# A change to a kernel

A Trainium2 kernel in raw Bass. Each change is traced through the code before it is run; then its result is given, and at the end why.

## The inputs

From the reference program:

~~~python
D_MODEL = 1024
BATCH = 1
SEQ = 512
DEPTH = 1
DEC_BATCH = 1
DEC_SEQ = 32
PAST_LEN = 256
CHUNK = 64
D_CONV = D_MODEL // 2
CONV_A_W = 3
D_SSD = D_MODEL // 2
SSD_HEAD_DIM = 64
SSD_HEADS = D_SSD // SSD_HEAD_DIM
SSD_GROUPS = 2
SSD_HPG = SSD_HEADS // SSD_GROUPS
SSD_STATE = 128
SSD_CONV_W = 4
XBC_DIM = D_SSD + 2 * SSD_GROUPS * SSD_STATE
IN_SIZES = (D_CONV, D_CONV, D_CONV, D_SSD, XBC_DIM, SSD_HEADS)
IN_DIM = sum(IN_SIZES)
D_MIX = D_CONV + D_SSD
N_MEM = 256
MEM_HEADS = 4
MEM_HEAD_DIM = D_MODEL // MEM_HEADS
D_ATT = MEM_HEADS * MEM_HEAD_DIM
PEER_HEADS = 8
N_KEYS = 128
N_EXPERTS = N_KEYS * N_KEYS
PEER_TOPK = 16
PEER_DK = 256
PEER_DK_HALF = PEER_DK // 2
PEER_BLOCK = 128
EPS = 1e-6
kernel_name = "hybrid_stream_conv_ssd_peer_step"
~~~

The reference program's inputs, by name, type and shape:

~~~text
x_prompt: float32 [1, 512, 1024]
x_sample: float32 [1, 32, 1024]
mem_prompt: float32 [1, 256, 1024]
cache_conv_a: float32 [1, 1, 2, 512]
cache_conv_ssd: float32 [1, 1, 3, 1024]
state_ssd: float32 [1, 1, 8, 64, 128]
cache_mem_k: float32 [1, 1, 256, 4, 256]
cache_mem_v: float32 [1, 1, 256, 4, 256]
ln_mix_w: float32 [1, 1024]
w_in: float32 [1, 1024, 3080]
conv_a_w: float32 [1, 3, 512]
conv_s_w: float32 [1, 4, 1024]
conv_s_b: float32 [1, 1024]
dt_bias: float32 [1, 8]
a_log: float32 [1, 8]
d_skip: float32 [1, 8]
ssd_norm_w: float32 [1, 512]
w_out: float32 [1, 1024, 1024]
ln_mem_w: float32 [1, 1024]
mem_norm_w: float32 [1, 1024]
w_mq: float32 [1, 1024, 1024]
w_mk: float32 [1, 1024, 1024]
w_mv: float32 [1, 1024, 1024]
w_mo: float32 [1, 1024, 1024]
ln_ffn_w: float32 [1, 1024]
w_pq: float32 [1, 1024, 2048]
sub_keys: float32 [1, 8, 2, 128, 128]
u_tab: float32 [1, 16384, 1024]
v_tab: float32 [1, 16384, 1024]
final_norm_w: float32 [1024]
~~~

## The kernel

This version passes the check below. Parts that the changes do not touch are left out, as marked.

~~~python
from contextlib import ExitStack
import numpy as np
import concourse.bass as bass
from concourse import mybir
ALU = mybir.AluOpType
ACT = mybir.ActivationFunctionType
AXX = mybir.AxisListType.X
F32 = mybir.dt.float32
U32 = mybir.dt.uint32
P = 128
D = 1024
DC = D // P
SEQ, SAM = 512, 32
NT = 5
NP = SEQ // P
# ... lines 16 to 18 left out
PH, NK, TOPK = 8, 128, 16
EPS = 1e-6
NEG = -3.0e38
NB = 8
BW = 256
NW = 3
# ... lines 25 to 35 stand in the diff
TG = [[0, 1], [2, 3, 4]]
ORDER = TG[0] + TG[1]
NG = [2 * P, 2 * P + SAM]
DENSE = [1, 2]
def rows(t):
    return P if t < NP else SAM
# ... lines 42 to 45 left out
def dense(g):
# ... lines 47 to 86 left out
    if g == 0:
        s += [("norm", 0, t) for t in TG[1]]
    early = TG[1] if g else [0]
    for m in range(16):
        s += [("pq", g, m)]
        if m % 4 == 0 and m:
            s += [("sc", t, m // 4 - 1) for t in early]
    s += [("sc", t, 3) for t in early]
    if g == 0:
# ... lines 96 to 104 stand in the diff
    if x[0] == "g":
        return ROW_US * (1 if x[1] == 0 or x[2] == 0 else 3 if x[2] == 1 else 2)
    if x[0] == "turn" and x[1] == 2:
        return 0.0
    return DVE_US.get(x[0], 0.0)
def rt(t, h):
    return [("rt", t, h, k) for k in range(4)]
def soft(t):
    return [("sme", t), ("smd", t)]
def merged(a, b):
    s, na, nb = [], 0, 0
    while na < len(a) or nb < len(b):
        if nb == len(b) or na < len(a) and nb * len(a) >= na * len(b):
            s.append(a[na])
            na += 1
        else:
# ... lines 121 to 132 stand in the diff
    lead = work.index(("sc", 0, 0)) + 1
    out, work = work[:lead], work[lead:] + dense(1)
    slots = []
    for i in range(GSTEPS):
        for k in range(TOPK):
            slots += [("g", i, k)]
            slots += [("leave", 0)] * (i == PH + 1 and k == 1) + [("leave", 3)] * (i == 2 * PH + 1 and k == 1)
# ... lines 140 to 194 stand in the diff
    out += extra + [("fold",), ("leave", NP), ("final", NP)]
    for t in DENSE:
        out += [("close", t), ("leave", t), ("final", t)]
    return out
PLAN = plan()
def jobs_of(seg):
    k = seg[0]
    if k == "const":
        return [("sm", "D"), ("hi", "D")]
    if k == "turn":
        return [(("xt", seg[1], seg[2], q), "A" if seg[1] == 2 else "D") for q in range(2)]
    if k == "memn":
        return [(("mt", seg[1], q), "D") for q in range(2)]
    if k == "in":
        _, g, b, m = seg
        return [(seg, "D" if b == "v" or (g == 0 and b[0] == "x" and m % 2) else "A")]
    if k in ("z", "kv", "q", "sk", "pq", "ho"):
        return [(seg, "A")]
# ... lines 213 to 218 stand in the diff
    if k == "s1":
        return [(("tx", seg[1]), "A"), (("tb", seg[1]), "A"), (("ac", seg[1]), "D"), (("cb", seg[1]), "D")]
    if k == "s2":
        return [(("ab", seg[1], 0), "A"), (("ab", seg[1], 1), "A")]
    if k == "s3":
        return [(("yo", seg[1]), "D"), (("yd", seg[1]), "D"), (("st", seg[1]), "D")]
    if k == "s4":
# ... lines 226 to 234 left out
ORD = {}
for _own in "AD":
    for _i, _k in enumerate(k for k, o in JOBS if o == _own):
        ORD[_k] = _i
ROOTS = [s for s in PLAN if s[0] in ("norm", "memn", "s4", "leave")]
# ... lines 240 to 244 left out
BLOCKS = []
# ... lines 246 to 268 left out
def build_program(nc, a, o):
    ctx = ExitStack()
    with ctx:
        def sb(name, shape, dt=F32):
            return ctx.enter_context(nc.sbuf_tensor(name, shape, dt))
        def sem(name):
            return ctx.enter_context(nc.semaphore(name))
# ... lines 276 to 280 left out
        iota = sb("iota", [P, P])
# ... lines 282 to 291 left out
        M = sb("M", [P, 33224])
        PT_ = sb("PEER", [P, 5960])
        PSB = ctx.enter_context(nc.psum_tensor("PSB", [P, 8, 512], F32))
        def cut(mem, off, *shape):
            n = int(np.prod(shape))
            v = mem[:, off:off + n]
            if len(shape) == 2:
                v = v.rearrange("p (a b) -> p a b", a=shape[0])
            if len(shape) == 3:
                v = v.rearrange("p (a b c) -> p a b c", a=shape[0], b=shape[1])
            return v
# ... lines 303 to 305 left out
        SMT, WDT, OC = EARLY[:, 704:704 + SM_ROWS], cut(EARLY, 816, DC, HS), EARLY[:, 880:944]
        E3, EX, HX, HU = EARLY[:, 944:968], EARLY[:, 968:992], cut(EARLY, 992, 8, 3), cut(EARLY, 1016, 4, 2)
        RING, SCO, ARO = 6144, 14336, 18432
        def ar(off, *shape):
            return cut(M, ARO + off, *shape)
        WB = cut(M, 0, NW, DC, BW)
        UBLK = cut(M, 0, SR, DC, P)
# ... lines 313 to 321 stand in the diff
        HO = ar(0, 2, 512)
        GB = ar(1168, 4, LG[1])
        XB = ar(2328, 8, LX[1])
        YBT = ar(4680, 4, NG[1])
        ZS = ar(5832, 3, 512)
        XTK = ar(7368, HS, HP)
        CT = ar(7368, 2, LX[1])
# ... lines 329 to 343 left out
        PR = ar(12488, MH, NMEM)
        PT = ar(13512, 8, P)
        QTg = [ar(0, DC, n) for n in NG]
        KB = [ar(0, 2, D), ar(2048, 2, D)]
        VV = ar(4096, 2, 2, D)
        KTB = ar(8192, 2, DC, NMEM)
        QPg = [ar(0, 16, n) for n in NG]
# ... lines 351 to 356 stand in the diff
            v = PT_[:, g_[0]:g_[0] + n]
            g_[0] += n
            if u:
                v = v.bitcast(U32)
            if len(shape) == 2:
                v = v.rearrange("p (a b) -> p a b", a=shape[0])
            if len(shape) == 3:
                v = v.rearrange("p (a b c) -> p a b c", a=shape[0], b=shape[1])
            return v
# ... lines 366 to 368 left out
        CO = COF.rearrange("p (a b) -> p a b", a=TOPK)
        CO2 = take_(256)
        CV, CP = take_(TOPK), take_(TOPK, u=True)
        CA = take_(2, TOPK, u=True)
        EQ, EQS = take_(2, TOPK, TOPK), take_(2, TOPK)
        SCS = take_(2, 256)
        I12 = take_(2, 2, P)
# ... lines 376 to 389 stand in the diff
        ev = {"A": sem("act_drained"), "D": sem("dve_drained")}
        act_step, dve_step = sem("act_step"), sem("dve_step")
        root_done = sem("root_done")
        xs_done = sem("xs_done")
        conv_done, silu_done, kept = sem("conv_done"), sem("silu_done"), sem("kept")
        oc_done, outs = sem("oc_done"), sem("outs")
        sp_nx, sp_e, sp_u, sp_l, ea_done, dta_done = map(sem, "sp_nx sp_e sp_u sp_l ea_done dta_done".split())
        da_done, dec_done, ex_done, le_done, m_done, xdt_done, xdd_done, hst_done, y_done = map(
            sem, "da_done dec_done ex_done le_done m_done xdt_done xdd_done hst_done y_done".split())
        ya_done, mx_done, p_done = map(sem, "ya_done mx_done p_done".split())
        topk_step, topk_done, lg_done, exps_done, gates_step, gates_done = map(
            sem, "topk_step topk_done lg_done exps_done gates_step gates_done".split())
        relaid_x, relaid_s = sem("relaid_x"), sem("relaid_s")
        ua_in, va_in = [sem(f"ua_in{r}") for r in range(RR)], [sem(f"va_in{r}") for r in range(RR)]
        u_used, v_added, gelu_done, w_done = map(sem, "u_used v_added gelu_done w_done".split())
        ublk_in, vblk_in = [sem(f"ublk_in{r}") for r in range(SR)], [sem(f"vblk_in{r}") for r in range(SR)]
# ... lines 406 to 411 stand in the diff
            return slice(s0 + (gap if t == NP else 0), s0 + (gap if t == NP else 0) + rows(t))
        def segs(g, hist):
            first = (slice(0, 256), slice(hist, hist + 256))
            if g == 0:
                return [first]
            s0 = 256 + {0: 2, 2: 4, 3: 6}[hist]
            return [first, (slice(256, 256 + SAM), slice(s0, s0 + SAM))]
        def wait_job(eng, key):
            eng.wait_ge(pe_done, SEQN[key] + 1)
        def wait_drained(eng, key):
            eng.wait_ge(ev[OWNER[key]], ORD[key] + 1)
        def bank_of(key):
            return PSB[:, SEQN[key] % NB, :]
        def bc(ap, shape):
            return ap.broadcast_to(shape)
        def ring_in(eng, arrived, i, s):
            eng.wait_ge(arrived[s % RR], 16 * (i * (TOPK // RR) + s // RR + 1))
        def softs_before(t):
            return SOFTS.index(t)
        def wait_routed(eng, t):
            eng.wait_ge(topk_done, routed_up_to(t))
        def score_at(t, b):
# ... lines 434 to 446 stand in the diff
            xp = a["x_prompt"].rearrange("b (t p) d -> (b t) p d", p=P)
            sp.dma_start(X[:, 0, :], xp[0]).then_inc(x_in[0], 16)
            load_block(sp, 0)
            for name, r, pat in (("ln_mix_w", SM_MIX, "l (c p) -> (l c) p"), ("mem_norm_w", SM_MEMN, "l (c p) -> (l c) p"),
# ... lines 451 to 464 left out
            for i in range(NW, len(BLOCKS)):
                name, col, key = BLOCKS[i]
                if i == BLOCK_AT[("w_in", 1536, 0)]:
                    for t in range(2, NP):
                        sp.dma_start(X[:, t, :], xp[t]).then_inc(x_in[t], 16)
                    sp.dma_start(X[0:SAM, NP, :], a["x_sample"].rearrange("b p d -> (b p) d")).then_inc(x_in[NP], 16)
                    sp.dma_start(GAIN[:, :], a["ln_ffn_w"].broadcast_to([P, D])).then_inc(gain_in, 16)
                if i == BLOCK_AT[("w_mq", 2 * BW, 0)]:
                    wait_drained(sp, ("kv", 0, 3, 1))
                    sp.dma_start(o["mk"].rearrange("l b (t p) h d -> p (l b t) (h d)", p=P), K0).then_inc(outs, 16)
                    wait_drained(sp, ("kv", 1, 3, 1))
                    sp.dma_start(o["mv"].rearrange("l b (t p) h d -> p (l b t) (h d)", p=P), V0).then_inc(outs, 16)
                if i == BLOCK_AT[("w_mq", 2 * BW, 1)]:
                    wait_drained(sp, ("oc",))
                    for dst, r, k in (("ca_p", 0, 8), ("ca_s", 8, 8), ("cs_p", 16, 24), ("cs_s", 40, 24)):
                        sp.dma_start(o[dst].rearrange("l b k (c p) -> (l b k c) p", p=P), OCT[r:r + k, :]).then_inc(outs, 16)
                    for j, dst in enumerate(("st_p", "st_s")):
                        wait_drained(sp, ("ho", j))
                        sp.dma_start(o[dst].rearrange("l b (x h) p n -> (h p) (l b x) n", h=2),
# ... lines 484 to 493 stand in the diff
                            wait_job(sp, ("o", 0, 3, 1))
                        else:
                            wait_drained(sp, ("ot", NP, 1))
                        sp.dma_start(SK, a["sub_keys"].rearrange("l h s k d -> k (l h s) d")).then_inc(sk_in, 16)
# ... lines 498 to 503 left out
                if b >= SR:
                    sp.wait_ge(lk_done, b - SR + 1)
                sp.dma_start(UBLK[:, b % SR], ublocks[b]).then_inc(ublk_in[b % SR], 16)
            def v_block(b):
# ... lines 508 to 513 stand in the diff
                sp.dma_start(dst, X[0:rows(t), t, :]).then_inc(y_out, 16)
            sp.wait_ge(xs_done, SCALED.index(("norm", 2, NP)) + 1)
            for q in range(1, 4):
                sp.dma_start(XN[q * SAM:(q + 1) * SAM, NP, :], XN[0:SAM, NP, :]).then_inc(relaid_x, 16)
# ... lines 518 to 526 left out
            wait_drained(sp, ("sc", NP, 3))
            for q in range(4):
                sp.dma_start(SCS[q * SAM:(q + 1) * SAM, :, :].rearrange("p h k -> p (h k)"),
                             score_at(NP, q)).then_inc(relaid_s, 16)
            for seg in PLAN:
                if seg[0] == "lk" and seg[1] + SR < NBLK:
# ... lines 533 to 538 stand in the diff
                if seg == ("vd", Y0_READY + 4):
                    leave(0)
            for t in FINALS[1:]:
                leave(t)
# ... lines 543 to 594 left out
        def _(pe):
            def open_job(key):
                n = SEQN[key]
                if n >= NB:
                    wait_drained(pe, JOBS[n - NB][0])
                return bank_of(key)
            def done(ins):
                ins.then_inc(pe_done, 1)
# ... lines 603 to 622 left out
            def turn(ph, t):
                pe.wait_ge(xs_done, SCALED.index(("norm", ph, t)) + 1)
# ... lines 625 to 632 left out
            def memn(t):
                pe.wait_ge(xs_done, SCALED.index(("memn", t)) + 1)
                for q in range(2):
                    transposes(("mt", t, q), [MEM[:, t, (4 * q + c) * P:(4 * q + c + 1) * P] for c in range(4)])
            def in_(g, b, m):
                if b == "gc" and m == 0:
                    wait_drained(pe, ("xt", 0, TG[g][-1], 1))
                col = {"gc": 512, "v": 1024, "gb": 0, "x0": 2048, "x1": 2560}[b]
# ... lines 641 to 655 left out
            def kv(k, q, mt):
                token_major(("kv", k, q, mt), use_block(("w_mk", "w_mv")[k], BW * q, 0), P, lambda c: MT[:, c, mt * P:(mt + 1) * P])
            def kt(g, st, q):
                if q == 0:
# ... lines 660 to 666 stand in the diff
                if t == TG[group(t)][0]:
                    pe.wait_ge(silu_done, 8 * (group(t) + 1))
                    pe.wait_ge(dta_done, group(t) + 1)
                n, g = rows(t), group(t)
                cs, lt = loc(t, 3), TG[g].index(t)
                b = open_job(("tx", t))
# ... lines 673 to 693 left out
            def s3(t):
# ... lines 695 to 719 left out
            def s4(t):
                pe.wait_ge(xs_done, SCALED.index(("s4", t)) + 1)
                transposes(("yt", t), [Y[0:rows(t), 2 * c:2 * c + 2, :] for c in range(4)])
            def ho(k):
                wait_drained(pe, ("st", NP - 1 + k))
# ... lines 725 to 735 left out
            def a1(t):
                g, n, st = group(t), rows(t), int(t == NP)
                if t == TG[g][0]:
                    wait_drained(pe, ("q", g, 7))
                    wait_drained(pe, ("kt", g, g, 3))
                kt_ = KT0 if g == 0 else KTB[:, st]
                for hp in range(2):
# ... lines 743 to 748 left out
                    done(last)
            def a2(t):
                g, n, st = group(t), rows(t), int(t == NP)
                v = V0 if g == 0 else VV[:, st]
                pe.wait_ge(p_done, pos(t) + 1)
                for q in range(2):
                    transposes(("pt", t, q), [PR[0:n, 2 * q + h, mc * P:(mc + 1) * P] for h in range(2) for mc in range(2)])
# ... lines 756 to 761 stand in the diff
                        h = (4 * q + c) // 2
                        for mc in range(2):
                            last = pe.matmul(b[:, c * P:c * P + n], v[:, mc, (4 * q + c) * P:(4 * q + c + 1) * P],
                                             PT[:, 2 * h + mc, 0:n], start=(mc == 0), stop=(mc == 1))
                    done(last)
# ... lines 767 to 770 left out
            def sk(g, q):
                pe.wait_ge(sk_in, 16 * (g + 1))
                transposes(("sk", g, q), [SK[:, 4 * q + j, :] for j in range(4)])
            def pq(g, m):
# ... lines 775 to 777 left out
            def sc(t, b4):
                g, n = group(t), rows(t)
                if b4 == 0:
                    wait_drained(pe, ("sk", g, 3))
                wait_drained(pe, ("pq", g, 4 * b4 + 3))
# ... lines 783 to 787 left out
            nbank = [0]
            def small_bank():
                n = nbank[0]
                nbank[0] += 1
                if n >= 2:
                    pe.wait_ge(g_out, n - 1)
                return PSB[:, 6 + n % 2, :]
            settled = []
            def settle():
                if not settled:
                    for key, _ in JOBS[-NB:]:
                        wait_drained(pe, key)
                    settled.append(True)
            def tt(t):
# ... lines 802 to 804 left out
                if t == 1:
                    transposes(("tt", 1), parts)
                    return
                settle()
                pe.wait_ge(g_out, nbank[0])
# ... lines 810 to 828 stand in the diff
                if b == 0:
                    pe.wait_ge(xd_done, 2)
                if b >= 2:
                    pe.wait_ge(h_done, b - 1)
                pe.wait_ge(ublk_in[b % SR], 16 * (b // SR + 1))
                for c in range(DC):
                    last = pe.matmul(PSB[:, 4 + b % 2, 0:2 * P], UBLK[:, b % SR, c, :], XN[:, 1:3, c * P:(c + 1) * P], start=(c == 0), stop=(c == DC - 1))
                last.then_inc(lk_done, 1)
            def vd(b):
                pe.wait_ge(vblk_in[b % SR], 16 * (b // SR + 1))
                pe.wait_ge(wr_done, b + 1)
# ... lines 840 to 844 left out
            def fold():
                pe.wait_ge(v_added, GSTEPS * TOPK)
                pe.wait_ge(g_out, nbank[0])
# ... lines 848 to 857 left out
        def _(act):
            def begin(key):
                wait_job(act, key)
                return bank_of(key)
            def drained(ins):
                ins.then_inc(ev["A"], 1)
# ... lines 864 to 868 left out
            def root_mean_square(key, junk, x, n, width):
                col = ROOTS.index(key)
                link(act.activation(junk, x, ACT.Square, scale=width ** -0.5, accum_out=SS[0:n, col:col + 1]))
                act.activation(SS[0:n, col:col + 1], SS[0:n, col:col + 1], ACT.Sqrt, bias=EPSC[0:n, :]).then_inc(root_done, 1)
            def norm(ph, t):
# ... lines 874 to 879 left out
            def turn(ph, t):
                n, g = rows(t), group(t)
                if ph == 2:
                    for q in range(2):
                        b = begin(("xt", 2, t, q)).rearrange("p (c m) -> p c m", c=4)
                        drained(act.copy(XTg[g][:, 4 * q:4 * q + 4, loc(t)], b[:, :, 0:n]))
# ... lines 886 to 889 left out
            def in_(g, b, m):
                if OWNER[("in", g, b, m)] == "D":
                    return
                dst, base, hist = {"gc": (U, 0, 2), "gb": (GB, 0, 0), "x0": (XB, 0, 3), "x1": (XB, 4, 3)}[b]
# ... lines 894 to 896 left out
                drained(last)
# ... lines 898 to 910 left out
            def z(g, q, t):
                b = begin(("z", g, q, t))
                drained(act.activation(ZS[0:rows(t), TG[g].index(t), q * BW:(q + 1) * BW], b[0:rows(t), 0:BW], ACT.Silu))
            def kv(k, q, mt):
                b = begin(("kv", k, q, mt))
                drained(act.copy((K0, V0)[k][:, mt, q * BW:(q + 1) * BW], b[:, 0:BW]))
            def s1(t):
# ... lines 918 to 921 left out
                drained(act.copy(XTK[0:n], b[0:n, :].rearrange("p (h q) -> p h q", h=HS)))
                b = begin(("tb", t))
                drained(act.copy(BT[0:n, :], b[0:n, 0:256]))
            def s2(t):
                n = rows(t)
                wait_drained(act, ("ac", t))
                for k in range(2):
# ... lines 929 to 933 left out
                    drained(last)
                act.wait_ge(ev["A"], ORD[("ab", t, 1)] + 1)
# ... lines 936 to 938 left out
            def s4(t):
# ... lines 940 to 942 left out
            def ho(k):
                if k == 0:
                    act.wait_ge(ya_done, 8)
                drained(act.copy(HO[:, k, :], begin(("ho", k))))
            def kt(g, st, q):
                if g == 1:
                    b = begin(("kt", g, st, q)).rearrange("p (c m) -> p c m", c=2)
                    drained(act.copy(KTB[:, st, 2 * q:2 * q + 2, :], b))
            def q_(g, m):
                if g == 1 and m == 0:
                    wait_job(act, ("kt", 1, 1, 3))
                drained(act.copy(QTg[g][:, m, :], begin(("q", g, m))[:, 0:NG[g]]))
            def keep_x(t):
# ... lines 956 to 958 left out
                act.copy(XN[:, t, :].rearrange("p (c n) -> p c n", c=DC), XTg[g][:, :, loc(t)]).then_inc(xd_done, 1)
            def a1(t):
# ... lines 961 to 963 left out
                for hp in range(2):
# ... lines 965 to 971 left out
                    drained(last)
            def a2(t):
                g, n = group(t), rows(t)
                for q in range(2):
                    b = begin(("pt", t, q)).rearrange("p (c m) -> p c m", c=4)
                    drained(act.copy(PT[:, 4 * q:4 * q + 4, 0:n], b[:, :, 0:n]))
                for q in range(2):
                    b = begin(("ot", t, q)).rearrange("p (c m) -> p c m", c=4)
                    drained(act.copy(QTg[g][:, 4 * q:4 * q + 4, loc(t)], b[:, :, 0:n]))
            def sk(g, q):
                b = begin(("sk", g, q))
                drained(act.copy(SKT[:, 4 * q:4 * q + 4, :], b.rearrange("p (c m) -> p c m", c=4)))
# ... lines 984 to 991 stand in the diff
                    act.wait_ge(outs, 16 * 8)
                b = begin(("sc", t, b4))
                drained(act.copy(score_at(t, b4), b[0:rows(t), :]))
            def soft_exp(t):
                act.wait_ge(lg_done, routed_up_to(t))
                gate = GATES[:, :, :] if t == NP else GATE[:, t, :, :]
                act.activation(gate, gate, ACT.Exp).then_inc(exps_done, 1)
            def gelu(i):
                par = i % 2
                act.wait_ge(u_used, (i + 1) * TOPK)
                act.activation(GH[:, par, :], HID[:, par, :], ACT.Gelu).then_inc(gelu_done, 1)
            def lk(b):
                if b == 0:
                    wait_job(act, ("pq", 1, 15))
                    act.wait_ge(xd_done, 2)
                act.wait_ge(lk_done, b + 1)
# ... lines 1008 to 1027 stand in the diff
                    act.wait_ge(closed, DENSE.index(t) + 2)
                elif t < NP:
                    act.wait_ge(v_added, (step_of(t, PH - 1) + 1) * TOPK)
                else:
# ... lines 1032 to 1041 left out
        def _(dve):
            def begin(key):
                wait_job(dve, key)
                return bank_of(key)
            def drained(ins):
                ins.then_inc(ev["D"], 1)
# ... lines 1048 to 1052 left out
            def inv_rms(key, n):
                col = ROOTS.index(key)
                dve.wait_ge(root_done, col + 1)
                link(dve.reciprocal(RS[0:n, col:col + 1], SS[0:n, col:col + 1]))
                return RS[0:n, col:col + 1]
            def scaled_drain(key, dst, col, n):
                b = begin(key).rearrange("p (c m) -> p c m", c=4)[:, :, 0:n]
                drained(dve.tensor_tensor(dst, b, bc(SMT[:, col:col + 4].unsqueeze(2), [P, 4, n]), ALU.mult))
            def const():
                b = begin("sm")
                drained(dve.tensor_copy(SMT[:, :], b[:, 0:SM_ROWS]))
                dve.wait_ge(ev["D"], 1)
                b = begin("hi")
                drained(dve.tensor_copy(HST[:, 1, :], b))
                dve.memset(HST[:, 0, :], 0.0).then_inc(hst_done, 1)
            def norm(ph, t):
                n, g = rows(t), group(t)
                rs = inv_rms(("norm", ph, t), n)
                if ph == 2:
                    dve.wait_ge(gain_in, 16)
                    dve.scalar_tensor_tensor(out=XN[0:n, t, :], in0=X[0:n, t, :], scalar=rs, in1=GAIN[0:n, :],
                                             op0=ALU.mult, op1=ALU.mult).then_inc(xs_done, 1)
                    return
                dve.tensor_scalar(XN[0:n, t, :], X[0:n, t, :], rs, None, ALU.mult).then_inc(xs_done, 1)
# ... lines 1077 to 1082 left out
            def memn(t):
                rs = inv_rms(("memn", t), P)
                dve.tensor_scalar(MEM[:, t, :], MEM[:, t, :], rs, None, ALU.mult).then_inc(xs_done, 1)
                for q in range(2):
                    scaled_drain(("mt", t, q), MT[:, 4 * q:4 * q + 4, t * P:(t + 1) * P], SM_MEMN + 4 * q, P)
            def in_(g, b, m):
                if b == "gc" and m == 0:
                    dve.wait_ge(const_ok, 2)
                    if g == 1:
                        dve.wait_ge(kept, 3)
                        wait_job(dve, ("sc", 1, 3))
# ... lines 1094 to 1102 left out
                if b == "v":
# ... lines 1104 to 1107 left out
                    drained(last)
# ... lines 1109 to 1112 left out
                drained(last)
# ... lines 1114 to 1116 left out
            def keep(g, b):
# ... lines 1118 to 1124 left out
                for j, first in ((0 if b == "u" else 16, 256), (8 if b == "u" else 40, 256 + SAM + nk)):
                    dst = OC[:, j:j + nk * width].rearrange("p (k c) -> p c k", k=nk)[:, s1_, :]
# ... lines 1127 to 1131 left out
            def ca(g, c):
                if c == 0:
                    wait_block(g, "gb")
# ... lines 1135 to 1140 left out
                dve.tensor_tensor(GB[:, c, 0:ln], GB[:, c, 0:ln], acc, ALU.mult).then_inc(ya_done, 1)
                dve.wait_ge(ya_done, 4 * g + c + 1)
            def cs(g, c):
# ... lines 1144 to 1156 left out
                dve.scalar_tensor_tensor(out=acc, in0=XB[:, c, 3:3 + ln], scalar=w(3), in1=acc, op0=ALU.mult, op1=ALU.add).then_inc(conv_done, 1)
            def dt(g):
# ... lines 1159 to 1165 left out
                drained(dve.tensor_tensor(DTV[:, 0, 0:2 * HS].rearrange("p (t h) -> p t h", h=HS),
                                          b[:, 0:2 * HS].rearrange("p (t h) -> p t h", h=HS),
                                          bc(VB[:, 0:HS].unsqueeze(1), [P, 2, HS]), ALU.add))
                dve.wait_ge(ev["D"], ORD[("dt", g)] + 1)
                dve.scalar_tensor_tensor(out=r(1), in0=r(0), scalar=-1.0, in1=r(0), op0=ALU.mult, op1=ALU.min).then_inc(sp_nx, 1)
                dve.wait_ge(sp_e, g + 1)
                dve.tensor_scalar(r(3), r(2), 1.0, None, ALU.add).then_inc(sp_u, 1)
# ... lines 1173 to 1190 left out
            def kt(g, st, q):
# ... lines 1192 to 1218 left out
            def s3(t):
# ... lines 1220 to 1222 left out
                dve.tensor_tensor(T1[0:n], b[0:n], bc(EX[0:n, 0:HS].unsqueeze(2), [n, HS, HP]), ALU.mult).then_inc(ev["D"], 1)
# ... lines 1224 to 1226 left out
                dve.tensor_tensor(T1[0:n], T1[0:n], b[0:n], ALU.add).then_inc(ev["D"], 1)
# ... lines 1228 to 1231 left out
                dve.tensor_tensor(HST[:, st, :], HST[:, st, :], b, ALU.add).then_inc(ev["D"], 1)
                link(dve.tensor_tensor(Y[0:n], Y[0:n], T1[0:n], ALU.add))
                dve.tensor_tensor(Y[0:n], Y[0:n], ZS[0:n, lt, :].rearrange("p (h q) -> p h q", h=HS), ALU.mult).then_inc(y_done, 1)
            def s4(t):
# ... lines 1236 to 1238 left out
                dve.tensor_scalar(Y[0:n], Y[0:n], rs, None, ALU.mult).then_inc(xs_done, 1)
                scaled_drain(("yt", t), YBT[:, :, loc(t)], SM_SSD, n)
            def residual(kind):
                def add(g, q, t):
# ... lines 1243 to 1245 left out
                    drained(dve.tensor_tensor(xs, b[0:n, 0:BW], xs, ALU.add))
                return add
            def a1(t):
                n, o4 = rows(t), (pos(t) % 2) * MH
                for hp in range(2):
# ... lines 1251 to 1253 left out
                    dve.tensor_scalar(mx, mx, -MD ** -0.5, None, ALU.mult).then_inc(mx_done, 1)
# ... lines 1255 to 1257 left out
                dve.tensor_tensor(PR[0:n], PR[0:n], bc(rc.unsqueeze(2), [n, MH, NMEM]), ALU.mult).then_inc(p_done, 1)
            def routing(t, hd):
# ... lines 1260 to 1262 left out
                def also(ins):
# ... lines 1264 to 1267 left out
                def keys():
                    if t == NP:
                        dve.wait_ge(relaid_s, 64)
                    else:
                        wait_drained(dve, ("sc", t, hd // 2))
# ... lines 1273 to 1299 left out
                def experts():
                    whole = [P, 2, TOPK, TOPK]
# ... lines 1302 to 1315 left out
                    else:
                        at = step_of(t, hd) * TOPK
                        dve.scalar_tensor_tensor(out=IDX[:, at:at + TOPK], in0=EQS[:, 0, :], scalar=float(NK),
                                                 in1=EQS[:, 1, :], op0=ALU.mult, op1=ALU.add).then_inc(topk_done, 1)
# ... lines 1320 to 1326 left out
            def soft_sum(t):
# ... lines 1328 to 1330 left out
                dve.tensor_reduce(GS[:, 0, 0:heads], gate, AXX, ALU.add).then_inc(gates_step, 1)
# ... lines 1332 to 1334 left out
                dve.tensor_tensor(gate, gate, bc(GS[:, 1, 0:heads].unsqueeze(2), [P, heads, TOPK]), ALU.mult).then_inc(gates_done, 1)
            def dot(i, s):
# ... lines 1337 to 1341 left out
                dve.tensor_tensor_reduce(u, u, XN[:, t, :], 1.0, 0.0, ALU.mult, ALU.add, HID[:, par, s:s + 1]).then_inc(u_used, 1)
            def weigh(i):
# ... lines 1344 to 1347 left out
                dve.tensor_tensor(WT[:, par, :], gate, GH[:, par, :], ALU.mult).then_inc(w_done, 1)
            def add(i, s):
# ... lines 1350 to 1354 left out
                if n == 2 * PH * TOPK:
                    dve.tensor_scalar(ACC, row, w, None, ALU.mult).then_inc(v_added, 1)
# ... lines 1357 to 1360 left out
                dve.scalar_tensor_tensor(out=acc, in0=row, scalar=w, in1=acc, op0=ALU.mult, op1=ALU.add).then_inc(v_added, 1)
# ... lines 1362 to 1369 left out
            def last_adds(i):
                weigh(i)
                for s in range(TOPK):
                    add(i, s)
            def tt(t):
                if t == 1:
                    b = begin(("tt", 1))
# ... lines 1377 to 1386 stand in the diff
                    last.then_inc(tt_out, 1)
            def fold():
                dve.wait_ge(fold_done, 1)
                for hf in range(2):
# ... lines 1391 to 1423 stand in the diff
                    x = X[:, t, hf * 512:(hf + 1) * 512]
                    last = dve.tensor_tensor(x, PSB[:, 2 * (t - 1) + hf, :], x, ALU.add)
                last.then_inc(closed, 1)
            def final(t):
                n = rows(t)
                rs = inv_rms(("leave", t), n)
                dve.wait_ge(gain_in, 32)
                x = X[0:n, t, :]
                dve.scalar_tensor_tensor(out=x, in0=x, scalar=rs, in1=GAIN[0:n, :], op0=ALU.mult, op1=ALU.mult).then_inc(y_norm, 1)
# ... lines 1433 to 1446 left out
def kernel(**inputs):
# ... lines 1448 to 1455 left out
    for name in _INS:
        arr = _np.ascontiguousarray(given[name])
        arrays[f"in_{name}"] = arr
        ins[name] = nc.dram_tensor(f"in_{name}", arr.shape, _mybir.dt.from_np(arr.dtype), kind="ExternalInput").ap()
# ... lines 1460 to 1464 left out
~~~

## The check

Each version is built for the chip and then run in the instruction-level simulator with its race detector on. The run must end, and the outputs must be finite and agree with the reference within bounds. A version can fail by a data race, a semaphore race, a deadlock, NaN or inf, wrong values, a read of memory that it has not written, or a refusal by the build. The simulator fills memory that was never written with NaN and refuses most reads of bytes that still belong to an earlier tile.

## Change 1, to the kernel above

~~~diff
--- before.py
+++ after.py
@@ -25,11 +25,13 @@
 RR = 4
 GSTEPS = 2 * PH + 2
 NBLK = NK
-HALF = NBLK // 2
-BT_TOK = 8
 OH_TOK = 4
+CH_TOK = 16
+NCH = 2 * P // CH_TOK
+GRP = 8
+GRING = 3
 SR = 3
-HRING = 8
+HRING = 24
 WRING = 4
 SM_MIX, SM_MEMN, SM_LMEM, SM_SSD, SM_CA, SM_CS, SM_CB, SM_HA, SM_HS = 0, 8, 16, 24, 28, 40, 72, 80, 88
 SM_ROWS = 112
@@ -96,9 +98,11 @@
         s += [("sc", 1, b) for b in range(4)]
     return s
 PE_US = {"const": 1.0, "turn": 1.3, "memn": 1.6, "in": 4.2, "q": 4.2, "pq": 4.2, "z": 3.8, "o": 3.8, "mo": 3.8, "kv": 3.8, "s1": 4, "s2": 6,
-         "s3": 8, "s4": 3, "a1": 7, "a2": 6, "sc": 0.9, "kt": 0.6, "sk": 0.6, "dt": 3, "tt": 0.4}
+         "s3": 8, "s4": 3, "a1": 7, "a2": 6, "sc": 0.9, "kt": 0.6, "sk": 0.6, "dt": 3, "tt": 0.4, "gb": 1.2}
 DVE_US = {"turn": 1.4, "memn": 2.4, "in": 0.3, "ca": 2.1, "cs": 2.2, "dt": 3.5, "s1": 2.6, "s2": 2.4, "s3": 4.8, "s4": 1.4, "o": 0.45, "mo": 0.45,
-          "a1": 3.8, "norm": 1.2, "keep": 0.3, "rt": 1.9, "smd": 0.8, "tt": 1.3, "final": 1.3, "add": 22.0}
+          "a1": 3.8, "norm": 1.2, "keep": 0.3, "rt": 1.9, "smd": 0.8, "tt": 0.6, "oh": 1.9, "final": 1.3, "add": 22.0}
+EARLY_SLOTS = 4 * (TOPK + 1)
+G0_SLOTS = TOPK
 LONG = ("in", "z", "o", "q", "mo", "pq")
 ROW_US = 1.31
 def dve_us(x):
@@ -121,12 +125,10 @@
             s.append(b[nb])
             nb += 1
     return s
-def gates(half, also):
-    s, n_also = [], len(also)
-    batches = 2 * P // BT_TOK
-    for n in range(batches):
-        s += [("oh", half, 2 * n), ("oh", half, 2 * n + 1), ("gb", half, n)]
-        s += also[n * n_also // batches:(n + 1) * n_also // batches]
+def batches(t):
+    s = []
+    for k in range(0, P // OH_TOK, 2):
+        s += [("oh", t, k), ("oh", t, k + 1), ("gb", t, k), ("gb", t, k + 1)]
     return s
 def plan():
     work = dense(0)
@@ -140,55 +142,70 @@
             slots += [("final", 0)] * (i == 2 * PH and k == 1) + [("final", 3)] * (i == 2 * PH + 1 and k == 8)
         slots += [("ge", i)]
     slots += [("add", GSTEPS - 1)]
-    early = 3 * (TOPK + 1)
+    early, mid = 3 * (TOPK + 1), EARLY_SLOTS
     first = [x for h in range(PH) for x in rt(0, h)] + soft(0)
     second = [x for h in range(PH) for x in rt(1, h)] + soft(1)
     extra = first[:4] + merged(first[4:], slots[:TOPK + 1]) + merged(second, slots[TOPK + 1:early])
-    slots = slots[early:]
+    extra += [("tt", 1)] + merged(batches(1), slots[early:mid])
+    slots = slots[mid:]
     t_pe = t_dve = 0.0
-    gone = set(out)
-    tail = work.index(("pq", 1, 3))
-    for w in work[:tail]:
-        while extra and w[0] in LONG and t_dve < t_pe:
+    gone, held, late, odd = set(out), [], [], 0
+    for w in work:
+        if w[0] in LONG:
+            out += held
+            t_pe += sum(PE_US["gb"] for x in held if x[0] == "gb")
+            held = []
+        while (extra or late) and w[0] in LONG and t_dve < t_pe:
+            odd += 1
+            if late and (odd % 2 or not extra):
+                out.append(late.pop(0))
+                t_dve += dve_us(out[-1])
+                continue
+            if not extra:
+                break
             x = extra[0]
             if x[0] == "rt" and ("sc", x[1], x[2] // 2) not in gone:
                 break
-            out.append(extra.pop(0))
+            if x[0] == "oh" and held:
+                break
+            extra.pop(0)
+            if x[0] in ("gb", "tt"):
+                held.append(x)
+                if x[0] == "tt":
+                    break
+                continue
+            out.append(x)
             t_dve += dve_us(x)
         out.append(w)
         gone.add(w)
         t_pe += PE_US.get(w[0], 0.0)
         t_dve = max(t_dve, t_pe - 10) + dve_us(w)
-    out += extra
-    for w in work[tail:]:
-        out.append(w)
-        if w == ("pq", 1, 4):
-            out += [("tt", 1)]
         if w[0] == "sc" and w[1] == NP and w[2] < 3:
-            out += rt(2, 2 * w[2]) + rt(2, 2 * w[2] + 1)
+            late += rt(2, 2 * w[2]) + rt(2, 2 * w[2] + 1)
+    out += held
     ahead = [("lk", b) for b in range(HRING)]
-    out += ahead[:1] + rt(2, 6) + ahead[1:2] + rt(2, 7) + [("sme", 2)]
-    g0 = gates(0, ahead[2:])
-    g0[12:12] = [("smd", 2), ("tt", 2)]
-    out += g0
+    lead = merged(late, extra) + ahead[:2] + rt(2, 6) + ahead[2:4] + rt(2, 7) + ahead[4:5] + soft(2)
+    out += lead + ahead[5:6] + slots[:2] + [("tt", 2)]
+    g0 = [("oh", 2, 0), ("oh", 2, 1), ahead[6]]
+    for k in range(0, P // OH_TOK, 2):
+        g0 += [("gb", 2, k), ("gb", 2, k + 1)] + [("oh", 2, k + 2), ("oh", 2, k + 3)] * (k + 2 < P // OH_TOK) + ahead[7 + k // 2:8 + k // 2]
+    g0 += ahead[7 + P // OH_TOK // 2:]
+    out += merged(g0, slots[2:G0_SLOTS])
+    slots = slots[G0_SLOTS:]
     routes = [x for h in range(PH) for x in rt(3, h)] + soft(3) + [x for h in range(2) for x in rt(NP, h)] + soft(NP)
     cut = slots.index(("g", PH - 1, 0))
     extra = routes[:4] + merged(routes[4:], slots[:cut]) + slots[cut:]
     total, used, nlk = sum(dve_us(x) for x in extra), 0.0, HRING
     out += [("w", b) for b in range(3)]
     for b in range(NBLK):
-        if b + 3 < NBLK and (b + 3) // HALF == b // HALF:
+        if b + 3 < NBLK:
             out.append(("w", b + 3))
         while extra and used < total * (b + 1) / (NBLK - 3):
             x = extra.pop(0)
             out.append(x)
             used += dve_us(x)
         out.append(("vd", b))
-        if b == HALF - 1:
-            out += gates(1, [("lk", x) for x in range(nlk, nlk + HRING)])
-            nlk += HRING
-            out += [("w", HALF + k) for k in range(3)]
-        elif nlk < NBLK and not HALF - HRING <= b < HALF:
+        if nlk < NBLK:
             out.append(("lk", nlk))
             nlk += 1
     assert nlk == NBLK
@@ -213,6 +230,8 @@
     if k == "kt":
         return [(seg, "A" if seg[1:3] != (0, 0) else "D")]
     if k == "sc":
+        return [(seg, "A")]
+    if seg[:2] == ("gb", 1):
         return [(seg, "A")]
     if k in ("dt", "o", "mo", "oc") or seg == ("tt", 1):
         return [(seg, "D")]
@@ -313,9 +332,10 @@
         VBLK = cut(M, SR * D, SR, D)
         UA, VA = cut(M, RING, RR, D), cut(M, RING + RR * D, RR, D)
         SCA = cut(M, SCO, 2, 2 * PH * NK)
-        GD = cut(M, SCO, 2, HALF, P)
+        STG = cut(M, SCO, 2, P, CH_TOK)
         ACC = XN[:, 0, :]
-        HR = ar(12488, HRING, 2 * P)
+        HR = ar(0, HRING, 2 * P)
+        GR = [ar(off, NCH, GRP, CH_TOK) for off in (12488, 6656, 8704)]
         WR = HST[:, :, :].rearrange("p a b -> p (a b)").rearrange("p (r n) -> p r n", r=WRING)
         LU, LG, LX = [2 + 256, 2 + 256 + 2 + SAM], [256, 256 + 2 + SAM], [3 + 256, 3 + 256 + 3 + SAM]
         U = ar(0, 4, LU[1])
@@ -351,6 +371,7 @@
         SKT = ar(4608, 16, P)
         SK = ar(6656, 16, P)
         SCB = ar(6656, 4, 512)
+        SCN = ar(8704, 4, 512)
         g_ = [0]
         def take_(*shape, u=False):
             n = int(np.prod(shape))
@@ -376,14 +397,14 @@
         GATE = take_(4, PH, TOPK)
         GATES = take_(2, TOPK)
         GS = take_(2, PH)
-        TT = take_(2, 5, P)
-        OHF = take_(2 * OH_TOK * 3 * HALF)
-        OH = [cut(OHF, k * OH_TOK * 3 * HALF, OH_TOK, 3, HALF) for k in range(2)]
+        TT = take_(2, 3, P)
+        OHF = take_(2 * OH_TOK * 2 * P)
+        OH = [cut(OHF, k * OH_TOK * 2 * P, OH_TOK, 2, P) for k in range(2)]
         HID, GH, WT = take_(2, TOPK), take_(2, TOPK), take_(2, TOPK)
         assert g_[0] <= 5960, g_[0]
         x_in = [sem(f"x_in{t}") for t in range(NT)]
         small_in, vec_in, mem_in, state_in, wdt_in = map(sem, "small_in vec_in mem_in state_in wdt_in".split())
-        kv_in, sk_in, gain_in = map(sem, "kv_in sk_in gain_in".split())
+        kb_in, vv_in, sk_in, gain_in = map(sem, "kb_in vv_in sk_in gain_in".split())
         w_in = [sem(f"w_in{i}") for i in range(NW)]
         const_step, const_ok = sem("const_step"), sem("const_ok")
         pe_done = sem("pe_done")
@@ -406,6 +427,7 @@
         lk_done, h_done, wr_done, vd_done = map(sem, "lk_done h_done wr_done vd_done".split())
         xd_done, oh_step, oh_done, oh_used, g_out, closed = map(sem, "xd_done oh_step oh_done oh_used g_out closed".split())
         tt_done, tt_out, fold_done = map(sem, "tt_done tt_out fold_done".split())
+        gs_out, gr_in = [sem(f"gs_out{r}") for r in range(2)], [sem(f"gr_in{r}") for r in range(GRING)]
         y_norm, y_out = sem("y_norm"), sem("y_out")
         def loc(t, gap=0):
             s0 = TG[group(t)].index(t) * P
@@ -434,13 +456,14 @@
             if t < 2:
                 return SCA[:, t, 512 * b:512 * (b + 1)]
             if t == NP:
-                return SCA[0:SAM, 0, 512 * b:512 * (b + 1)]
+                return SCN[0:SAM, b, :]
             if t == 2:
                 return SCB[:, b, :]
             return [GAIN[:, 0:512], GAIN[:, 512:1024], EARLY[:, 0:512], EARLY[:, 512:1024]][b]
         def load_block(sp, i):
             name, col, _ = BLOCKS[i]
             sp.dma_start(WB[:, i % NW], a[name][0, :, col:col + BW].rearrange("(c p) n -> p c n", p=P)).then_inc(w_in[i % NW], 16)
+        spill = nc.dram_tensor("gate_spill", (NCH, P, P * CH_TOK), F32, kind="Internal").ap()
         block = ctx.enter_context(nc.Block())
         @block.sync
         def _(sp):
@@ -484,10 +507,10 @@
                                      HO[:, j].rearrange("p (x n) -> p x n", x=4)).then_inc(outs, 16)
                     wait_job(sp, ("o", 1, 3, NP))
                     sp.wait_ge(outs, 16 * 8)
-                    sp.dma_start(KB[0], o["mk"].rearrange("l b (t p) h d -> p (l b t) (h d)", p=P)).then_inc(kv_in, 16)
-                    sp.dma_start(KB[1], a["cache_mem_k"].rearrange("l b (t p) h d -> p (l b t) (h d)", p=P)).then_inc(kv_in, 16)
-                    sp.dma_start(VV[:, 0], o["mv"].rearrange("l b (t p) h d -> p (l b t) (h d)", p=P)).then_inc(kv_in, 16)
-                    sp.dma_start(VV[:, 1], a["cache_mem_v"].rearrange("l b (t p) h d -> p (l b t) (h d)", p=P)).then_inc(kv_in, 16)
+                    sp.dma_start(KB[0], o["mk"].rearrange("l b (t p) h d -> p (l b t) (h d)", p=P)).then_inc(kb_in, 16)
+                    sp.dma_start(KB[1], a["cache_mem_k"].rearrange("l b (t p) h d -> p (l b t) (h d)", p=P)).then_inc(kb_in, 16)
+                    sp.dma_start(VV[:, 0], o["mv"].rearrange("l b (t p) h d -> p (l b t) (h d)", p=P)).then_inc(vv_in, 16)
+                    sp.dma_start(VV[:, 1], a["cache_mem_v"].rearrange("l b (t p) h d -> p (l b t) (h d)", p=P)).then_inc(vv_in, 16)
                 for g in range(2):
                     if i == BLOCK_AT[(("w_mo", "w_pq")[g], 0, g)]:
                         if g == 0:
@@ -508,6 +531,11 @@
                 if b >= SR:
                     sp.wait_ge(vd_done, b - SR + 1)
                 sp.dma_start(VBLK[:, b % SR], vblocks[b]).then_inc(vblk_in[b % SR], 16)
+            rows_of = spill.rearrange("c p (k x) -> k p c x", x=GRP * CH_TOK)
+            def gate_group(k):
+                if k >= GRING:
+                    sp.wait_ge(wr_done, GRP * (k - GRING + 1))
+                sp.dma_start(GR[k % GRING].rearrange("p c i x -> p c (i x)"), rows_of[k]).then_inc(gr_in[k % GRING], 16)
             def leave(t):
                 sp.wait_ge(y_norm, FINALS.index(t) + 1)
                 dst = yp[t] if t < NP else o["y_sample"].rearrange("b p d -> (b p) d")
@@ -533,6 +561,14 @@
                     u_block(seg[1] + SR)
                 if seg[0] == "vd" and seg[1] + SR < NBLK:
                     v_block(seg[1] + SR)
+                if seg == ("gb", DENSE[1], P // OH_TOK - 1):
+                    sp.wait_ge(relaid_s, 64)
+                    for r in range(2):
+                        sp.wait_ge(gs_out[r], 16 * NCH // 2)
+                    for k in range(GRING):
+                        gate_group(k)
+                if seg[0] == "vd" and seg[1] % GRP == GRP - 1 and seg[1] // GRP + GRING < NBLK // GRP:
+                    gate_group(seg[1] // GRP + GRING)
                 if seg == ("vd", GAIN_FREE + 4):
                     sp.wait_ge(topk_done, ROUTED[(3, 3)] + 1)
                     sp.dma_start(GAIN[:, :], a["final_norm_w"].rearrange("(o d) -> o d", o=1).broadcast_to([P, D])).then_inc(gain_in, 16)
@@ -660,7 +696,7 @@
                     if g == 0:
                         wait_drained(pe, ("kv", 0, 3, 1))
                     else:
-                        pe.wait_ge(kv_in, 16 * 4)
+                        pe.wait_ge(kb_in, 32)
                 src = K0 if g == 0 else KB[st]
                 transposes(("kt", g, st, q), [src[:, mc, (2 * q + j) * P:(2 * q + j + 1) * P] for j in range(2) for mc in range(2)])
             def s1(t):
@@ -756,6 +792,8 @@
                 wait_drained(pe, ("pt", t, 1))
                 if g == 0:
                     wait_drained(pe, ("kv", 1, 3, 1))
+                else:
+                    pe.wait_ge(vv_in, 32)
                 for q in range(2):
                     b = open_job(("ot", t, q))
                     for c in range(4):
@@ -810,19 +848,21 @@
                 for k in range(3):
                     last = pe.transpose(PSB[:, 7, k * P:(k + 1) * P], parts[k], ident[:, :])
                 last.then_inc(tt_done, 1)
-            def gb(half, n):
-                settle()
-                if half == 0 and n == 5:
-                    pe.wait_ge(tt_out, 1)
-                bank = small_bank()
-                for k in range(2):
-                    m = half * 2 * P // OH_TOK + 2 * n + k
-                    pe.wait_ge(oh_done, m + 1)
-                    for j in range(OH_TOK):
-                        col = (k * OH_TOK + j) * HALF
-                        hot = OH[m % 2][:, j, :, :]
-                        last = pe.matmul(bank[:, col:col + HALF], hot[:, 1 - half:3 - half, :].rearrange("p a b -> p (a b)"),
-                                         hot[:, 2 * half, :], start=True, stop=True)
+            def gb(t, n):
+                m = DENSE.index(t) * P // OH_TOK + n
+                if t == DENSE[0]:
+                    bank = open_job(("gb", t, n))
+                else:
+                    settle()
+                    bank = small_bank()
+                    if n == 0:
+                        pe.wait_ge(tt_out, 1)
+                pe.wait_ge(oh_done, m + 1)
+                for j in range(OH_TOK):
+                    last = pe.matmul(bank[:, j * P:(j + 1) * P], OH[m % 2][:, j, 1, :], OH[m % 2][:, j, 0, :], start=True, stop=True)
+                if t == DENSE[0]:
+                    done(last)
+                else:
                     last.then_inc(oh_used, 1)
             def lk(b):
                 settle()
@@ -984,8 +1024,6 @@
             def pq(g, m):
                 drained(act.copy(QPg[g][:, m, :], begin(("pq", g, m))[:, 0:NG[g]]))
             def sc(t, b4):
-                if (t, b4) == (NP, 0):
-                    wait_routed(act, 0)
                 if (t, b4) == (3, 0):
                     act.wait_ge(xs_done, SCALED.index(("norm", 2, NP)) + 1)
                 if (t, b4) == (3, 2):
@@ -1008,20 +1046,29 @@
                 if b >= HRING:
                     act.wait_ge(wr_done, b - HRING + 1)
                 act.activation(HR[:, b % HRING, :], PSB[:, 4 + b % 2, 0:2 * P], ACT.Gelu).then_inc(h_done, 1)
-            nbank = [0]
-            def gb(half, n):
-                tok = BT_TOK * n
-                act.wait_ge(oh_used, half * 2 * P // OH_TOK + 2 * n + 2)
-                if half == 0 and n == 0:
-                    wait_job(act, ("sc", NP, 3))
-                    act.wait_ge(relaid_s, 64)
-                if half == 0 and tok == P:
-                    wait_routed(act, 2)
-                if half == 1 and n == 0:
-                    act.wait_ge(wr_done, HALF)
-                dst = GD[:, tok // P, :, tok % P:tok % P + BT_TOK]
-                act.copy(dst, PSB[:, 6 + nbank[0] % 2, :].rearrange("p (k i) -> p i k", k=BT_TOK)).then_inc(g_out, 1)
-                nbank[0] += 1
+            def gb(t, n):
+                tok = DENSE.index(t) * P + OH_TOK * n
+                c, at = tok // CH_TOK, tok % CH_TOK
+                if at == 0 and c < 2:
+                    wait_routed(act, DENSE[0])
+                if at == 0 and c >= 2:
+                    act.wait_ge(gs_out[c % 2], 16 * (c // 2))
+                if t == DENSE[0]:
+                    bank = begin(("gb", t, n))
+                else:
+                    act.wait_ge(oh_used, n + 1)
+                    bank = PSB[:, 6 + n % 2, :]
+                copied = act.copy(STG[:, c % 2, :, at:at + OH_TOK], bank.rearrange("p (k i) -> p i k", k=OH_TOK))
+                if t == DENSE[0]:
+                    drained(copied)
+                else:
+                    copied.then_inc(g_out, 1)
+                if at + OH_TOK == CH_TOK:
+                    if t == DENSE[0]:
+                        act.wait_ge(ev["A"], ORD[("gb", t, n)] + 1)
+                    else:
+                        act.wait_ge(g_out, n + 1)
+                    act.dma_start(spill[c], STG[:, c % 2, :, :].rearrange("p i x -> p (i x)")).then_inc(gs_out[c % 2], 16)
             def leave(t):
                 n = rows(t)
                 if t in DENSE:
@@ -1377,10 +1424,7 @@
                 else:
                     dve.wait_ge(tt_done, 1)
                     b = PSB[:, 7, :]
-                dve.tensor_copy(TT[:, t - 1, 0:2, :].rearrange("p a k -> p (a k)"), b[:, 0:2 * P])
-                dve.tensor_scalar(TT[:, t - 1, 2, :], b[:, P:2 * P], float(-HALF), None, ALU.add)
-                dve.tensor_scalar(TT[:, t - 1, 3, :], b[:, 0:P], float(-HALF), None, ALU.add)
-                last = dve.tensor_copy(TT[:, t - 1, 4, :], b[:, 2 * P:3 * P])
+                last = dve.tensor_copy(TT[:, t - 1, :, :].rearrange("p a k -> p (a k)"), b[:, 0:3 * P])
                 if t == 1:
                     drained(last)
                 else:
@@ -1391,33 +1435,34 @@
                     x = X[0:SAM, NP, hf * 512:(hf + 1) * 512]
                     last = dve.tensor_tensor(x, PSB[0:SAM, 6 + hf, :], x, ALU.add)
                 last.then_inc(closed, 1)
-            def oh(half, n):
-                m = half * 2 * P // OH_TOK + n
-                t, c = n * OH_TOK // P, n * OH_TOK % P
-                if m == 0:
+            def oh(t, n):
+                d = DENSE.index(t)
+                m, c = d * P // OH_TOK + n, n * OH_TOK
+                if n == 0 and d == 0:
                     wait_drained(dve, ("tt", 1))
-                if m == P // OH_TOK:
+                if n == 0 and d == 1:
                     dve.wait_ge(tt_out, 1)
-                if m >= 2:
-                    dve.wait_ge(oh_used, m - 1)
+                if d == 1 and n >= 2:
+                    dve.wait_ge(oh_used, n - 1)
+                elif m >= 2:
+                    wait_job(dve, ("gb", DENSE[0], m - 2))
                 hot = OH[m % 2]
-                whole = [P, OH_TOK, 3, HALF]
-                keys = TT[:, t, half:half + 3, c:c + OH_TOK].rearrange("p a k -> p k a")
-                dve.tensor_tensor(hot, bc(iota[:, 0:HALF].unsqueeze(1).unsqueeze(1), whole), bc(keys.unsqueeze(3), whole),
+                whole = [P, OH_TOK, 2, P]
+                keys = TT[:, d, 0:2, c:c + OH_TOK].rearrange("p a k -> p k a")
+                dve.tensor_tensor(hot, bc(iota[:, :].unsqueeze(1).unsqueeze(1), whole), bc(keys.unsqueeze(3), whole),
                                   ALU.is_equal).then_inc(oh_step, 1)
                 dve.wait_ge(oh_step, m + 1)
-                first = hot[:, :, 2 * half, :]
-                dve.tensor_tensor(first, first, bc(TT[:, t, 4, c:c + OH_TOK].unsqueeze(2), [P, OH_TOK, HALF]), ALU.mult).then_inc(oh_done, 1)
+                first = hot[:, :, 0, :]
+                dve.tensor_tensor(first, first, bc(TT[:, d, 2, c:c + OH_TOK].unsqueeze(2), [P, OH_TOK, P]), ALU.mult).then_inc(oh_done, 1)
             def w(b):
                 dve.wait_ge(h_done, b + 1)
                 if b >= WRING:
                     dve.wait_ge(vd_done, b - WRING + 1)
-                if b == 0:
-                    dve.wait_ge(g_out, 2 * P // BT_TOK)
-                if b == HALF:
-                    dve.wait_ge(g_out, 4 * P // BT_TOK)
-                two = lambda x: x.rearrange("p (t k) -> p t k", t=2)
-                dve.tensor_tensor(two(WR[:, b % WRING, :]), two(HR[:, b % HRING, :]), GD[:, :, b % HALF, :], ALU.mult).then_inc(wr_done, 1)
+                k = b // GRP
+                if b % GRP == 0:
+                    dve.wait_ge(gr_in[k % GRING], 16 * (k // GRING + 1))
+                runs = lambda x: x.rearrange("p (c x) -> p c x", c=NCH)
+                dve.tensor_tensor(runs(WR[:, b % WRING, :]), runs(HR[:, b % HRING, :]), GR[k % GRING][:, :, b % GRP, :], ALU.mult).then_inc(wr_done, 1)
             def close(t):
                 dve.wait_ge(vd_done, NBLK)
                 for hf in range(2):
~~~

### Trace

1. The diff in order.
 - Constants: HALF and BT_TOK go; CH_TOK=16, NCH=16, GRP=8, GRING=3 come; HRING goes 8 to 24.
 - Cost tables; `gates` becomes `batches(t)`.
 - `plan`: tile 1's gate batches move into dense work; `late` holds rt(2,·); `held` delays gb/tt; there is no half switch.
 - `jobs_of`: ("gb",1,n) becomes a job owned by A.
 - Memory: STG replaces GD, HR moves to ar(0), GR and SCN are new, TT is [2,3,P], OH is [4,2,128].
 - Semaphores: kv_in splits into kb_in/vv_in; gs_out and gr_in are new; DRAM `gate_spill` is new.
 - SP: KB/VV loads, `gate_group`.
 - PE: kt, a2 and gb. ACT: sc and gb with a DMA. DVE: tt, oh, w.

2. Space. M gives 33224-18432 = 14792 words after ARO. HR = 24*256 = 6144 (0..6144). Each GR is 16*8*16 = 2048: 12488..14536, 6656..8704, 8704..10752. SCN is 8704..10752. STG is 2*128*16 = 4096 at 14336..18432. All fit. In PEER, TT goes 1280 to 768 and OHF goes 1536 to 2048, net zero.

3. Does HR at 0 overwrite QPg[1] (16*288 = 4608 words) or SKT (4608..6656) while scores need them? Only PE sc reads them. Every lk stands after the whole `work` loop, and ACT waits `act.wait_ge(lk_done, b + 1)`. The Trainium skill on TensorE says MATMULs complete in program order, so lk_done implies the sc matmuls ended. QPg and SKT were written by ACT and drained before those matmuls. Closed.

4. Is SCN free when sc(NP,0) writes it? KTB spans 8192..12288 and covers it. KTB is read by a1 on PE, earlier than sc(NP,·), and ACT starts with `begin(("sc", t, b4))`, a wait on pe_done. VV ends at 8192, SK and SCB at 8704. The removed `wait_routed(act, 0)` guarded SCA, which NP no longer uses.

5. STG overlays SCA (scores of tiles 0 and 1). For c=0 and c=1, `wait_routed(act, DENSE[0])` waits for tile 1's routing, with tile 0's before it. Later chunks reuse a slot only after `act.wait_ge(gs_out[c % 2], 16 * (c // 2))`: c=2 waits 16, c=8 waits 64 on gs_out[0], c=15 waits 112 on gs_out[1]. Each is the full count of all previous DMAs of that parity, so no two DMAs share a semaphore in flight.

6. Does the ACT DMA read STG before the copies land? A queue order would not be enough. At chunk end, tile 1 waits `ev["A"]` at ORD+1 and tile 2 waits `g_out, n + 1`, each naming the last copy. For n=3, 4 copies of 4 tokens make 16. At n=31 of tile 2, tok = 128+124 = 252, c=15, at=12, closing the chunk. Closed.

7. Layout. The matmul puts key 1 on partitions and key 0 in the columns, 128 per token, 4 tokens making 512 fp32, one bank. All four have start=True on disjoint columns and none accumulates, so cleared bits do no harm. `p (k i) -> p i k` gives [128,128,4], the slice of STG. spill[c] is row p, offset i*16+tok. `c p (k x) -> k p c x` with x=128 makes k = i//8 and x = (i%8)*16+tok, matching GR [16,8,16]. In w, column c*16+x of HR is token 16c+x and `GR[...][:, :, b % GRP, :]` is [P,16,16]. The shapes agree.

8. OH slots. oh(1,n≥2) waits job gb(1,n-2). oh(2,0) has m=32 and waits gb(1,30); oh(2,1) waits gb(1,31). oh(2,n≥2) waits oh_used n-1; only tile 2 increments it, so it means gb(2,n-2). For n=31 it waits 30. The parities match. TT is read at c up to 124..128. The second instruction waits `oh_step, m + 1` on the first.

9. Banks. Tile 1 batches use open_job in the ring of eight. Tile 2 uses `small_bank`, 6+n%2, and ACT reads `6 + n % 2`; the printed callers give nbank = n. tt(2) writes bank 7 and gb(2,0) waits `tt_out, 1` before gb(2,1) could touch it. lk uses 4 and 5 after settle(). At most three jobs could be pending elsewhere? `out += held` and `merged(late, extra)` put every gb(1,·) before ahead[0], so JOBS[-8:] covers the ring. Closed.

10. Spill read. SP at ("gb",2,31) waits gs_out[r] ≥ 16*16//2 = 128 for both, eight DMAs each, so all 16 chunks have landed. It also waits `relaid_s, 64`, so GR[2] over SCN is safe. GR[1] over SCB: tile 2's score reads precede oh(2,·) on DVE, whose oh_done leads by PE and ACT to gs_out. GR[0] over PR/PT follows by the same chain. gate_group(3) comes at vd(7) with wr_done 8; group 15 comes at vd(103) with wr_done 8*13 = 104. w(24) waits gr_in[0] ≥ 32, issued well before. Refills of one gr_in follow w's that waited for the previous count.

11. Could a wait form a cycle? In `batches` the order is oh, oh, gb, gb. A held gb blocks the next oh through `x[0] == "oh" and held`, so oh(1,n+2) never precedes gb(1,n). ahead indices: 0..5, 6, then 7..22 for k=0..30, then 23; total 24 = HRING. lk(24) comes after vd(0) and waits wr_done 1; w(0) is earlier. The last lk, 127, is at b=103, so the assert holds. While SP waits gs_out, lk(22) and lk(23) stand later in the plan, and their U blocks were requested at lk(19) and lk(20). No cycle.

12. Can `late` rt(2,·) cut into an unfinished rt(1,·) and spoil CO or CV? late first fills at sc(NP,0), after pq(1,4). By the cost tables, extra through soft(1) needs about 62+21+84+62 = 229 us. PE time up to there is about 420 us, less roughly 105 us of DVE's own work and perhaps 40 us lost to the clamp `t_pe - 10`. About 275 us remains, so rt(1) should be used up. The margin is near 45 us by a rough sum. `dense` is partly left out, so this is likely rather than exact.

13. kv_in split. kt(1) reads KB only and waits kb_in 32, both loads in full. a2 for g=1 reads VV and now waits vv_in 32 before the first matmul. KTB starts at 8192, above VV, so early kt drains do not touch the landing VV.

14. Slots: each of steps 0..3 is 17 entries, so mid=68 begins at g(4,0). Taking 2 and then up to 16 leaves ge(4) first, and ("g",7,0) is still present for `cut`. The order of g and ge is unchanged.

15. Operands: the ACT DMA has SBUF source and DRAM destination, both allowed, 128 rows of 8 KiB. The group load has 512-byte runs, 16 per partition, far under 65,535 descriptors. iota is [P,P] and now all 128 columns are read; its fill is left out. Whether an unseen line still names HALF or kv_in cannot be read here.

16. Weighing. No certain fault was found. The riskiest new access is the group load into GR from `gate_spill`, over SCN, SCB and PR/PT; `sp.wait_ge(gs_out[r], 16 * NCH // 2)` with relaid_s 64 closes it. The remaining doubt is the cost-driven interleaving of step 12. The forecast is a pass.

Verdict before the run: it passes the check (chance of passing: 79 in 100).

### Result

The version passed the check.

## Why change 1 passed

A near version failed with a semaphore race:

~~~text
SemaphoreRace: Activation (I-8755) waits for semaphore $188 gs_out >= 16, which can be met by Activation (I-8704) (incremented it to 16) and also by Activation (I-8751) (incremented it to 32): on hardware the wait may pass after either.
~~~

From that version to this one (the hunks that bear on the fault; 3 others are left out):

~~~diff
--- before.py
+++ after.py
@@ -421,5 +428,5 @@
         xd_done, oh_step, oh_done, oh_used, g_out, closed = map(sem, "xd_done oh_step oh_done oh_used g_out closed".split())
         tt_done, tt_out, fold_done = map(sem, "tt_done tt_out fold_done".split())
-        gs_out, gr_in = sem("gs_out"), [sem(f"gr_in{r}") for r in range(GRING)]
+        gs_out, gr_in = [sem(f"gs_out{r}") for r in range(2)], [sem(f"gr_in{r}") for r in range(GRING)]
         y_norm, y_out = sem("y_norm"), sem("y_out")
         def loc(t, gap=0):
@@ -557,5 +564,6 @@
                 if seg == ("gb", DENSE[1], P // OH_TOK - 1):
                     sp.wait_ge(relaid_s, 64)
-                    sp.wait_ge(gs_out, 16 * NCH)
+                    for r in range(2):
+                        sp.wait_ge(gs_out[r], 16 * NCH // 2)
                     for k in range(GRING):
                         gate_group(k)
@@ -1045,5 +1053,5 @@
                     wait_routed(act, DENSE[0])
                 if at == 0 and c >= 2:
-                    act.wait_ge(gs_out, 16 * (c - 1))
+                    act.wait_ge(gs_out[c % 2], 16 * (c // 2))
                 if t == DENSE[0]:
                     bank = begin(("gb", t, n))
@@ -1061,5 +1069,5 @@
                     else:
                         act.wait_ge(g_out, n + 1)
-                    act.dma_start(spill[c], STG[:, c % 2, :, :].rearrange("p i x -> p (i x)")).then_inc(gs_out, 16)
+                    act.dma_start(spill[c], STG[:, c % 2, :, :].rearrange("p i x -> p (i x)")).then_inc(gs_out[c % 2], 16)
             def leave(t):
                 n = rows(t)
~~~

The riskiest place is the reuse of the two `STG` slots while their DMAs to `spill` may still be in flight. Chunk c overwrites slot `c % 2`, so chunk c-2's DMA must have finished reading it. `act.wait_ge(gs_out[c % 2], 16 * (c // 2))` ensures this: c=2 needs 16 on `gs_out[0]`, c=15 needs 112 on `gs_out[1]`, in each case every earlier DMA of that parity. A slot's next DMA is issued only after that wait, so no semaphore has two in flight.

The near version had one `gs_out` and waited `16 * (c - 1)`. At c=2 that is 16, with chunks 0 and 1 both outstanding. The message fits: I-8704 "incremented it to 16", I-8751 "incremented it to 32", and I-8755 waits for >= 16. These are likely the DMAs of chunks 0 and 1 and the wait at c=2.

The deciding rule is in the message, and the Trainium skill's DMA page agrees: two DMAs in flight on one semaphore can jointly fill the count before the earlier one has landed, so a wait that counts only the earlier one needs a semaphore of its own for each slot, unless the later increment is ordered after the wait or after the increments that the wait counts.

The SP side waits 16*16//2 = 128 on each semaphore, all eight DMAs per parity, before reading `spill`.

On a chip. No chip run of this version is shown, and a pass in the simulator leaves that open.

The trace in hindsight. The forecast was right. Step 5 decided it, with the exact counts per parity; step 6 (copy before DMA) and step 10 (128 on both semaphores) complete the path.

Step 12 was a rough sum over a partly left-out `dense`. The pass settles, in the simulator, that its interleaving did no harm, but not the 45 us margin. Step 9 leaves its question about pending jobs without a direct answer, though the order it gives and `settle()` cover it. Step 16 ranks the group load riskiest, while the near version broke at the `STG` reuse wait. Step 15's doubts about the iota fill and unseen uses of HALF or kv_in are settled by the pass.

To carry over. When a change drains a double buffer by DMA and reuses its slots, check that each wait counts every DMA on its semaphore whose increment is ordered neither after the wait nor after the increments that the wait counts. One semaphore per in-flight slot, with each wait at the full count of the DMAs issued so far on it, is one way to get this.
